# Zero-padded full-height query operand for the low-order score matmul in both self-attention layers, with extra SBUF taken from the DMA scratch

A Trainium2 kernel in Tile, reviewed for correctness before it was run.

## The reference

~~~python
import math
import jax, jax.numpy as jnp
from jax import lax
import numpy as np
D_MODEL = 1024
BATCH = 1
SEQ = 512
DEPTH = 2
N_MEM = 256
HEAD_DIM = 64
ROT_DIM = HEAD_DIM // 4
ROPE_THETA = 500000.0
EPS = 1e-6
NEG_INF = -1e30
N_MIXERS = 3
A_HEADS = D_MODEL // HEAD_DIM
A_WIDTH = A_HEADS * HEAD_DIM
A_PATTERNS = ((128, 1), (512, 4), (2048, 16))
A_BLOCK = 64
B_HEADS = D_MODEL // (2 * HEAD_DIM)
B_WIDTH = B_HEADS * 2 * HEAD_DIM
B_QBLOCK = 128
C_HEADS = D_MODEL // HEAD_DIM
C_KV_HEADS = max(1, C_HEADS // 8)
C_GROUP = C_HEADS // C_KV_HEADS
C_Q_WIDTH = C_HEADS * HEAD_DIM
C_KV_WIDTH = C_KV_HEADS * HEAD_DIM
C_RADIUS = 128
C_BLOCK = 128
X_HEADS = 4
X_HEAD_DIM = D_MODEL // X_HEADS
_FF_RAW = -(-8 * D_MODEL // 3)
D_FF = -(-_FF_RAW // 256) * 256
N_A = len(range(0, DEPTH, N_MIXERS))
N_B = len(range(1, DEPTH, N_MIXERS))
N_C = len(range(2, DEPTH, N_MIXERS))
kernel_name = "hybrid_dilated_diff_swa_encoder"
def rms_norm(x, g):
    xf = x.astype(jnp.float32)
    y = xf * lax.rsqrt(jnp.mean(xf * xf, axis=-1, keepdims=True) + EPS)
    return (y * g.astype(jnp.float32)).astype(x.dtype)
def split_heads(t, n):
    b, s, _ = t.shape
    return t.reshape(b, s, n, -1).transpose(0, 2, 1, 3)
def merge_heads(t):
    b, n, s, d = t.shape
    return t.transpose(0, 2, 1, 3).reshape(b, s, n * d)
def rope_tables(positions):
    inv_freq = ROPE_THETA ** (-jnp.arange(0, ROT_DIM, 2, dtype=jnp.float32) / ROT_DIM)
    ang = positions.astype(jnp.float32)[..., None] * inv_freq
    return jnp.cos(ang), jnp.sin(ang)
def apply_partial_rope(t, cos, sin):
    shape = (cos.shape[0],) + (1,) * (t.ndim - 3) + cos.shape[1:]
    c = cos.reshape(shape).astype(t.dtype)
    s = sin.reshape(shape).astype(t.dtype)
    half = ROT_DIM // 2
    t1, t2, rest = t[..., :half], t[..., half:ROT_DIM], t[..., ROT_DIM:]
    return jnp.concatenate([t1 * c - t2 * s, t2 * c + t1 * s, rest], axis=-1)
def banded_attention(q, k, v, radius, block, sink=None):
    L = q.shape[-2]
    nb = -(-L // block)
    pad = nb * block - L
    def pad_seq(t, lo, hi):
        return jnp.pad(t, [(0, 0)] * (t.ndim - 2) + [(lo, hi), (0, 0)])
    qb = pad_seq(q, 0, pad).reshape(q.shape[:-2] + (nb, block, q.shape[-1]))
    def band(t):
        tp = pad_seq(t, block, block + pad).reshape(t.shape[:-2] + (nb + 2, block, t.shape[-1]))
        return jnp.concatenate([tp[..., :-2, :, :], tp[..., 1:-1, :, :], tp[..., 2:, :, :]], axis=-2)
    kb, vb = band(k), band(v)
    s = jnp.einsum('...gnqd,...nkd->...gnqk', qb, kb,
                   preferred_element_type=jnp.float32) * (q.shape[-1] ** -0.5)
    qpos = jnp.arange(nb * block).reshape(nb, block, 1)
    kpos = (jnp.arange(nb)[:, None, None] - 1) * block + jnp.arange(3 * block)[None, None, :]
    valid = (jnp.abs(kpos - qpos) <= radius) & (kpos >= 0) & (kpos < L)
    s = jnp.where(valid, s, NEG_INF)
    m = jnp.max(s, axis=-1, keepdims=True)
    if sink is not None:
        sink = sink.astype(jnp.float32)
        m = jnp.maximum(m, sink)
    p = jnp.exp(s - m)
    denom = jnp.sum(p, axis=-1, keepdims=True)
    if sink is not None:
        denom = denom + jnp.exp(sink - m)
    o = jnp.einsum('...gnqk,...nkd->...gnqd', p.astype(v.dtype), vb,
                   preferred_element_type=jnp.float32) / denom
    lse = (m + jnp.log(denom))[..., 0]
    o = o.reshape(o.shape[:-3] + (nb * block, o.shape[-1]))[..., :L, :]
    lse = lse.reshape(lse.shape[:-2] + (nb * block,))[..., :L]
    return o, lse
def dilated_attention_mixer(u, w_in, w_out, cos, sin):
    b, s_len, _ = u.shape
    q, k, v = jnp.split(u @ w_in, 3, axis=-1)
    q = apply_partial_rope(split_heads(q, A_HEADS), cos, sin)
    k = apply_partial_rope(split_heads(k, A_HEADS), cos, sin)
    v = split_heads(v, A_HEADS)
    outs, lses = [], []
    for window, dil in A_PATTERNS:
        radius = window // (2 * dil)
        def by_residue(t):
            return t.reshape(b, A_HEADS, s_len // dil, dil, HEAD_DIM).swapaxes(2, 3)
        o, lse = banded_attention(by_residue(q)[..., None, :, :], by_residue(k), by_residue(v),
                                  radius, A_BLOCK)
        outs.append(o[..., 0, :, :].swapaxes(2, 3).reshape(b, A_HEADS, s_len, HEAD_DIM))
        lses.append(lse[..., 0, :].swapaxes(2, 3).reshape(b, A_HEADS, s_len))
    w = jax.nn.softmax(jnp.stack(lses), axis=0)
    o = jnp.einsum('pbhs,pbhsd->bhsd', w, jnp.stack(outs))
    return merge_heads(o).astype(u.dtype) @ w_out
def differential_attention_mixer(u, w_in, w_out, lam_q1, lam_k1, lam_q2, lam_k2, sub_g,
                                 cos, sin, layer_idx):
    b, s_len, _ = u.shape
    q, k, v = jnp.split(u @ w_in, 3, axis=-1)
    def qk_heads(t):
        return t.reshape(b, s_len, B_HEADS, 2, HEAD_DIM).transpose(0, 2, 3, 1, 4)
    q = apply_partial_rope(qk_heads(q), cos, sin)
    k = apply_partial_rope(qk_heads(k), cos, sin)
    v = split_heads(v, B_HEADS)
    lam_init = 0.8 - 0.6 * math.exp(-0.3 * layer_idx)
    f32 = jnp.float32
    lam = (jnp.exp(jnp.sum(lam_q1.astype(f32) * lam_k1.astype(f32)))
           - jnp.exp(jnp.sum(lam_q2.astype(f32) * lam_k2.astype(f32))) + lam_init)
    nqb = s_len // B_QBLOCK
    qb = q.reshape(b, B_HEADS, 2, nqb, B_QBLOCK, HEAD_DIM).transpose(3, 0, 1, 2, 4, 5)
    scale = HEAD_DIM ** -0.5
    def one_block(qblk):
        sc = jnp.einsum('bhcqd,bhckd->bhcqk', qblk, k, preferred_element_type=f32) * scale
        p = jax.nn.softmax(sc, axis=-1)
        a = p[:, :, 0] - lam * p[:, :, 1]
        return jnp.einsum('bhqk,bhkd->bhqd', a.astype(v.dtype), v, preferred_element_type=f32)
    o = lax.map(one_block, qb)
    o = o.transpose(1, 2, 0, 3, 4).reshape(b, B_HEADS, s_len, 2 * HEAD_DIM)
    o = rms_norm(o, sub_g) * (1.0 - lam_init)
    return merge_heads(o).astype(u.dtype) @ w_out
def windowed_gqa_sink_mixer(u, w_in, w_out, sink, cos, sin):
    b, s_len, _ = u.shape
    qkv = u @ w_in
    q = qkv[..., :C_Q_WIDTH]
    k = qkv[..., C_Q_WIDTH:C_Q_WIDTH + C_KV_WIDTH]
    v = qkv[..., C_Q_WIDTH + C_KV_WIDTH:]
    q = apply_partial_rope(split_heads(q, C_HEADS), cos, sin)
    k = apply_partial_rope(split_heads(k, C_KV_HEADS), cos, sin)
    v = split_heads(v, C_KV_HEADS)
    q = q.reshape(b, C_KV_HEADS, C_GROUP, s_len, HEAD_DIM)
    o, _ = banded_attention(q, k, v, C_RADIUS, C_BLOCK,
                            sink=sink.reshape(1, C_KV_HEADS, C_GROUP, 1, 1, 1))
    o = o.reshape(b, C_HEADS, s_len, HEAD_DIM)
    return merge_heads(o).astype(u.dtype) @ w_out
def memory_cross_attention(u, mem_n, wq, wkv, wo):
    q = split_heads(u @ wq, X_HEADS)
    k, v = jnp.split(mem_n @ wkv, 2, axis=-1)
    k = split_heads(k, X_HEADS)
    v = split_heads(v, X_HEADS)
    s = jnp.einsum('bhqd,bhkd->bhqk', q, k,
                   preferred_element_type=jnp.float32) * (X_HEAD_DIM ** -0.5)
    p = jax.nn.softmax(s, axis=-1)
    o = jnp.einsum('bhqk,bhkd->bhqd', p.astype(v.dtype), v)
    return merge_heads(o) @ wo
def swiglu_ffn(u, w_gate_up, w_down):
    g, up = jnp.split(u @ w_gate_up, 2, axis=-1)
    return (jax.nn.silu(g) * up) @ w_down
def setup_inputs(seed: int = 0) -> dict:
    key = jax.random.key(seed)
    ks = iter(jax.random.split(key, 32))
    def nrm(shape, scale):
        return jax.random.normal(next(ks), shape, jnp.float32) * scale
    def dense(shape):
        return nrm(shape, shape[-2] ** -0.5)
    def gain(shape):
        return 1.0 + nrm(shape, 0.05)
    x = nrm((BATCH, SEQ, D_MODEL), 1.0)
    mem = nrm((BATCH, N_MEM, D_MODEL), 1.0)
    offset = jax.random.randint(next(ks), (BATCH, 1), 0, 4096, dtype=jnp.int32)
    positions = jnp.arange(SEQ, dtype=jnp.int32)[None, :] + offset
    return {
        "x": x, "mem": mem, "positions": positions,
        "mix_pre_g": gain((DEPTH, D_MODEL)), "mix_post_g": gain((DEPTH, D_MODEL)),
        "mem_pre_g": gain((DEPTH, D_MODEL)), "mem_kv_g": gain((DEPTH, D_MODEL)),
        "mem_post_g": gain((DEPTH, D_MODEL)),
        "ffn_pre_g": gain((DEPTH, D_MODEL)), "ffn_post_g": gain((DEPTH, D_MODEL)),
        "a_w_in": dense((N_A, D_MODEL, 3 * A_WIDTH)), "a_w_out": dense((N_A, A_WIDTH, D_MODEL)),
        "b_w_in": dense((N_B, D_MODEL, 3 * B_WIDTH)), "b_w_out": dense((N_B, B_WIDTH, D_MODEL)),
        "b_lam_q1": nrm((N_B, HEAD_DIM), 0.1), "b_lam_k1": nrm((N_B, HEAD_DIM), 0.1),
        "b_lam_q2": nrm((N_B, HEAD_DIM), 0.1), "b_lam_k2": nrm((N_B, HEAD_DIM), 0.1),
        "b_sub_g": gain((N_B, 2 * HEAD_DIM)),
        "c_w_in": dense((N_C, D_MODEL, C_Q_WIDTH + 2 * C_KV_WIDTH)),
        "c_w_out": dense((N_C, C_Q_WIDTH, D_MODEL)),
        "c_sink": nrm((N_C, C_HEADS), 0.5),
        "x_wq": dense((DEPTH, D_MODEL, D_MODEL)), "x_wkv": dense((DEPTH, D_MODEL, 2 * D_MODEL)),
        "x_wo": dense((DEPTH, D_MODEL, D_MODEL)),
        "w_gate_up": dense((DEPTH, D_MODEL, 2 * D_FF)), "w_down": dense((DEPTH, D_FF, D_MODEL)),
    }
def reference(x, mem, positions, mix_pre_g, mix_post_g, mem_pre_g, mem_kv_g, mem_post_g,
              ffn_pre_g, ffn_post_g, a_w_in, a_w_out, b_w_in, b_w_out, b_lam_q1, b_lam_k1,
              b_lam_q2, b_lam_k2, b_sub_g, c_w_in, c_w_out, c_sink, x_wq, x_wkv, x_wo,
              w_gate_up, w_down):
    cos, sin = rope_tables(positions)
    h = x
    for i in range(DEPTH):
        kind, j = i % N_MIXERS, i // N_MIXERS
        u = rms_norm(h, mix_pre_g[i])
        if kind == 0:
            y = dilated_attention_mixer(u, a_w_in[j], a_w_out[j], cos, sin)
        elif kind == 1:
            y = differential_attention_mixer(u, b_w_in[j], b_w_out[j], b_lam_q1[j], b_lam_k1[j],
                                             b_lam_q2[j], b_lam_k2[j], b_sub_g[j], cos, sin, i)
        else:
            y = windowed_gqa_sink_mixer(u, c_w_in[j], c_w_out[j], c_sink[j], cos, sin)
        h = h + rms_norm(y, mix_post_g[i])
        u = rms_norm(h, mem_pre_g[i])
        y = memory_cross_attention(u, rms_norm(mem, mem_kv_g[i]), x_wq[i], x_wkv[i], x_wo[i])
        h = h + rms_norm(y, mem_post_g[i])
        u = rms_norm(h, ffn_pre_g[i])
        y = swiglu_ffn(u, w_gate_up[i], w_down[i])
        h = h + rms_norm(y, ffn_post_g[i])
    return h
_drawn_inputs = setup_inputs
def setup_inputs(seed=0):
    import zlib
    import numpy as np
    out = dict(_drawn_inputs(seed))
    spreads = {}
    factors = {}
    for name, (base, spread) in spreads.items():
        noise = np.random.default_rng([zlib.crc32(name.encode()), seed]).standard_normal(out[name].shape)
        drawn = base * np.exp(spread * noise) if base else spread * noise
        out[name] = __import__('jax').numpy.asarray(drawn.astype(out[name].dtype))
    for name, factor in factors.items():
        out[name] = (out[name] * factor).astype(out[name].dtype)
    return out
~~~

## The kernel before

This version passed the check below.

Parts that the change does not touch are left out, as marked.

~~~python
import math
import numpy as np
import concourse.bass as bass
from concourse import mybir
F32 = mybir.dt.float32
F32R = mybir.dt.float32r
BF16 = mybir.dt.bfloat16
I32 = mybir.dt.int32
AF = mybir.ActivationFunctionType
ALU = mybir.AluOpType
AX = mybir.AxisListType
P = 128
S = 512
D = 1024
NB = S // P
DK = D // P
FT = 22
NMEM = 256
EPS = 1e-6
NEG = -1e30
LAM_INIT = 0.8 - 0.6 * math.exp(-0.3)
TWO_PI = 2.0 * math.pi
def _chop(v, bits):
    m, e = math.frexp(v)
    s = 1 << bits
    return math.floor(m * s) / s * 2.0 ** e
C1 = _chop(TWO_PI, 11)
C2 = _chop(TWO_PI - C1, 11)
C3 = TWO_PI - C1 - C2
MAGIC = 1.5 * 2.0 ** 23
class Null:
    def __getattr__(self, name):
        return Null()
    def __call__(self, *a, **k):
        return Null()
class Trunk:
    def __init__(self, tc, t, stack):
        self.tc = tc
        self.t = t
        pool = stack.enter_context(tc.tile_pool(name="sb", bufs=1))
        psum = stack.enter_context(
            tc.tile_pool(name="ps", bufs=1, space=bass.MemoryType.PSUM)
        )
        def sb(name, shape, dt=F32):
            return pool.tile(shape, dt, name=name)
        self.h = [sb(f"h{b}", [P, D]) for b in range(NB)]
        self.uh = sb("uh", [P, DK, S], F32R)
        self.ul = sb("ul", [P, DK, S], F32R)
        self.pool = pool
        self.R = [pool.tile([P, 2, S], F32R, name=f"r{i}", tag=f"r{i}") for i in range(22)]
        self.raw = [sb(f"raw{i}", [P, D]) for i in range(2)]
        self.wh = [sb(f"wh{i}", [P, D], F32R) for i in range(3)]
        self.wl = [sb(f"wl{i}", [P, D], F32R) for i in range(3)]
        self.g = [sb(f"g{i}", [P, D]) for i in range(2)]
        self.f = [sb(f"f{i}", [P, S]) for i in range(10)]
        self.junk = sb("junk", [P, D], BF16)
        self.ident = sb("ident", [P, P])
        self.mask = sb("mask", [P, 896])
        self.rc = sb("rc", [P, S])
        self.rs = sb("rs", [P, S])
        self.small = sb("small", [P, 160])
        self.half = sb("mhalf", [P, 1])
        self.lam = sb("lam", [P, 1])
        self.gsub = sb("gsub", [P, 1])
        self.bank = [psum.tile([P, S], F32, name=f"bank{i}") for i in range(8)]
    def run(self):
        self.plan = []
        self.nc, self.planning = Null(), True
        self.emit()
        self.nc, self.planning = self.tc.nc, False
        self.emit()
    def reset(self):
        self.issued = self.loaded = self.taken = self.nring = 0
        self.busy = set()
        self.pinned = None
        self.rot = {}
        self.nsmall = 0
        self.clock = 0.0
        self.due = []
        self.mark = {}
        self.tbanks = self.bank[6:8]
        self.accs = self.bank[0:3]
        self.sbanks = self.bank[4:6]
    def pick(self, what, items):
        i = self.rot.get(what, 0)
        self.rot[what] = i + 1
        return items[i % len(items)]
    def stat(self, n):
        if self.nsmall + n > 160:
            self.nsmall = 0
        a = self.small[:, self.nsmall : self.nsmall + n]
        self.nsmall += n
        return a
    def accbank(self):
        return self.pick("acc", self.accs)
    def sbank(self):
        return self.pick("s", self.sbanks)
    def tbank(self):
        return self.pick("t", self.tbanks)
    def pin(self, on):
        if self.planning:
            return
        if on and self.pinned is None:
            self.pinned = self.tc.manual_schedule(engines={mybir.EngineType.PE})
            self.pinned.__enter__()
        if not on and self.pinned is not None:
            self.pinned.__exit__(None, None, None)
            self.pinned = None
    def later(self, delay, fn):
        self.due.append((self.clock + delay, len(self.due), fn))
    def tick(self, cost):
        self.clock += cost
        while self.due and min(self.due)[0] <= self.clock:
            d = min(self.due)
            self.due.remove(d)
            d[2]()
    def flush(self):
        while self.due:
            d = min(self.due)
            self.due.remove(d)
            d[2]()
    def drive(self, dense, att=None, rate=1.0):
        streams = [dense, att] if att is not None else [dense]
        need = [None] * len(streams)
        done = [0.0] * len(streams)
        live = [True] * len(streams)
        base = [None]
        stuck = 0
        def free(i):
            return live[i] and (need[i] is None or need[i]())
        def step(i):
            try:
                if i == 1 and self.PRIO and not self.planning:
                    with self.tc.high_priority(offset=self.PRIO):
# ... lines 135 to 161 left out
    def split(self, src, hi, lo):
        self.nc.scalar.activation(hi, src, AF.Copy)
        self.nc.vector.tensor_sub(lo, src, hi.bitcast(F32))
    def buffers(self, name):
# ... lines 166 to 168 left out
    def plain(self, i):
        return None if self.planning else self.pool.tile([P, D], F32, name=f"m{i}", tag=f"r{i}")
    def restore(self, i):
        if not self.planning:
            self.R[i] = self.pool.tile([P, 2, S], F32R, name=f"r{i}", tag=f"r{i}")
# ... lines 174 to 179 left out
    def issue(self):
        while not self.planning and self.issued < len(self.plan):
# ... lines 182 to 190 left out
            if i < 3:
                eng = self.START[i]
            self.nc.scalar.activation(hi, raw, AF.Copy)
            (self.nc.gpsimd if eng else self.nc.vector).tensor_tensor(
                lo, raw, hi.bitcast(F32), ALU.subtract
            )
# ... lines 197 to 219 left out
    def mean(self, ss, add=EPS):
        m = self.stat(1)
        self.nc.gpsimd.tensor_scalar(m, ss, 1.0 / D, add, ALU.mult, ALU.add)
        return m
    def rsqrt(self, m):
        q = self.stat(1)
        self.nc.gpsimd.tensor_tensor(q, m, self.half, ALU.pow)
        return q
    def transposes(self, u, hi, lo):
        nc = self.nc
        tb = self.tbank()
        for k in range(4):
            nc.tensor.transpose(
                tb[:, k * P : (k + 1) * P], u[:, k * P : (k + 1) * P], self.ident
            )
        tv = tb.rearrange("p (k t) -> p k t", k=4)
        nc.scalar.activation(hi, tv, AF.Copy)
        nc.vector.tensor_sub(lo, tv, hi.bitcast(F32))
    def norm_block(self, b, g, delay):
        h = self.h[b]
        ts = slice(b * P, (b + 1) * P)
        r = self.rsqrt(self.mean(self.square(h)))
        for j in range(2):
            js = slice(j * S, (j + 1) * S)
            u = self.pick("un", self.f[5:9])
            self.nc.vector.scalar_tensor_tensor(u, h[:, js], r, g[:, js], ALU.mult, ALU.mult)
            ks = slice(4 * j, 4 * j + 4)
            self.later(
                delay + 0.7 * j,
                lambda u=u, ks=ks: self.transposes(u, self.uh[:, ks, ts], self.ul[:, ks, ts]),
            )
    def feat(self, out, wh, wl, xh, xl, cols):
# ... lines 252 to 255 left out
        for k in range(DK):
            nc.tensor.matmul(out, wh[:, k], xh(k)[:, cols], start=k == 0, stop=False)
            nc.tensor.matmul(out, wh[:, k], xl(k)[:, cols], start=False, stop=False)
            nc.tensor.matmul(out, wl[:, k], xh(k)[:, cols], start=False, stop=k == DK - 1)
            yield cost
    def u_h(self, k):
# ... lines 262 to 264 left out
    def feats(self, items, halves=0, eng=0, guards=None):
        full = slice(0, S)
        if halves:
            ws = [self.weight(src, eng=eng) for src, _ in items[:halves]]
            banks = self.bank[0:halves]
            self.rot["acc"] = 0
            for c in (slice(0, 256), slice(256, 512)):
                if c.start:
                    self.flush()
# ... lines 274 to 287 left out
    def close(self, w, ktiles, act, ready, gpost, gnext, spares, between=None):
# ... lines 289 to 294 left out
        def mm(b, c, w, out):
            hi, lo = [x.rearrange("p (k n) -> p k n", k=2) for x in w[:2]]
            ts = slice(b * P, (b + 1) * P)
            for kk in range(2):
                k = 2 * c + kk
                ah, al = act(k)
                nc.tensor.matmul(out, ah[:, ts], hi[:, kk], start=k == 0, stop=False)
                nc.tensor.matmul(out, ah[:, ts], lo[:, kk], start=False, stop=False)
                nc.tensor.matmul(
                    out, al[:, ts], hi[:, kk], start=False, stop=k == ktiles - 1
                )
                yield 0.65
# ... lines 307 to 311 left out
            ws = []
            for c in range(nchunk - 1):
                ws.append(self.weight(w[0, c]))
                yield lambda c=c: ready(2 * c + 1)
                for b in early:
                    yield from mm(b, c, ws[c], banks[b])
            yield lambda: ready("scores")
            if between is not None:
                between()
            self.tbanks = self.bank[6:7]
            for c in range(nchunk - 1):
                for b in late:
                    yield from mm(b, c, ws[c], banks[b])
                if c == 0:
                    yield lambda: ready(ktiles - 1)
                self.used(ws[c][2])
            c = nchunk - 1
            wt = self.weight(w[0, c], *spares[0])
            for b in range(NB):
                yield from mm(b, c, wt, banks[b])
            self.used(wt[2])
        else:
            self.tbanks = self.bank[6:7]
            for c in range(nchunk):
                wt = self.weight(w[0, c])
                for b in range(NB):
                    yield from mm(b, c, wt, banks[b])
                self.used(wt[2])
        for b in range(NB):
            m0[b] = self.mean(self.square(banks[b]))
            nc.vector.tensor_mul(yg[b], banks[b], gpost()[:, :S])
        self.tbanks = self.bank[6:8]
        banks = [self.bank[i] for i in (3, 0, 4, 5)]
        last = []
        for c in range(nchunk):
            if c < nchunk - tail:
                wt = self.weight(w[1, c])
                for b in range(NB):
                    yield from mm(b, c, wt, banks[b])
                self.mark["n1", c] = self.clock
                self.used(wt[2])
                continue
            if c == nchunk - tail:
                self.pin(True)
            last.append((c, self.weight(w[1, c], *spares[1 + c - nchunk + tail])))
        for b in range(NB):
            for c, wt in last:
                yield from mm(b, c, wt, banks[b])
            if b == NB - 1:
                for c, wt in last:
                    self.used(wt[2])
            self.finish(b, banks[b], yg[b], m0[b], gpost(), gnext)
    def finish(self, b, bank, y0, m0, gpost, gnext):
        nc = self.nc
        y1 = self.f[4]
        ss = self.square(bank)
        nc.vector.tensor_mul(y1, bank, gpost[:, S:])
        r = self.rsqrt(self.mean(ss, m0))
        h = self.h[b]
        for j, y in enumerate((y0, y1)):
            js = slice(j * S, (j + 1) * S)
            nc.vector.scalar_tensor_tensor(h[:, js], y, r, h[:, js], ALU.mult, ALU.add)
            if gnext is None:
                nc.sync.dma_start(self.t["out"][b * P : (b + 1) * P, js], h[:, js])
        if gnext is not None:
            self.norm_block(b, gnext(), 5.5)
    def setup(self):
        nc, t = self.nc, self.t
        def x(b):
            nc.sync.dma_start(self.h[b], t["x"][b * P : (b + 1) * P, :])
        self.extra = [self.plain(i) for i in (4, 5, 6)]
        nc.vector.memset(self.half, -0.5)
        x(0)
        g = None
        for w in self.FIRST:
            if w == "g":
                g = self.gain(0, t["mix_pre_g"][0:1])
            elif w == "i":
                nc.sync.dma_start(self.ident, t["ident"])
            elif w in "123":
                x(int(w))
            else:
                self.fetch(self.loaded + 1)
        for w in "01w23":
            if w == "w":
                self.issue()
                continue
            b = int(w)
            self.norm_block(b, g, 0.0 if b < 2 else 1.5 * b)
            if b < 2:
                self.flush()
    DIRECT = (7,)
    START = (1, 0, 1)
    FIRST = "i1gww23www"
    def rope_tables(self):
        nc, t = self.nc, self.t
        n = 4 * 8
        pos = self.f[0][:, 0:4].bitcast(I32)
        nc.sync.dma_start(pos, t["positions"])
        inv = self.f[0][:, 8:16]
        nc.sync.dma_start(inv, t["inv"].to_broadcast([P, 8]))
        g = nc.vector
        posf = self.f[0][:, 16:20]
        g.tensor_copy(posf, pos)
        def tl(i):
            return self.f[1][:, i * n : (i + 1) * n]
        ang, kk, khi, klo, r, a, sn, cs = [tl(i) for i in range(8)]
        for b in range(4):
            g.tensor_scalar(ang[:, b * 8 : b * 8 + 8], inv, posf[:, b : b + 1], None, ALU.mult)
        g.tensor_scalar(kk, ang, 1.0 / TWO_PI, None, ALU.mult)
        g.tensor_scalar(kk, kk, MAGIC, None, ALU.add)
        g.tensor_scalar(kk, kk, MAGIC, None, ALU.subtract)
        g.tensor_scalar(khi, kk, 1.0 / 4096, None, ALU.mult)
        g.tensor_scalar(khi, khi, MAGIC, None, ALU.add)
        g.tensor_scalar(khi, khi, MAGIC, None, ALU.subtract)
        g.tensor_scalar(khi, khi, 4096.0, None, ALU.mult)
        g.tensor_tensor(klo, kk, khi, ALU.subtract)
        src = ang
        for c in (C1, C2, C3):
            for q in (khi, klo):
                g.tensor_scalar(a, q, c, None, ALU.mult)
                g.tensor_tensor(r, src, a, ALU.subtract)
                src = r
        lim = 3.1415925
        g.tensor_scalar(r, r, lim, -lim, ALU.min, ALU.max)
        nc.scalar.activation(sn, r, AF.Sin)
        g.tensor_scalar(a, r, -1.0, None, ALU.mult)
        g.tensor_tensor(a, a, r, ALU.max)
        g.tensor_scalar(a, a, -1.0, 0.5 * math.pi, ALU.mult, ALU.add)
        nc.scalar.activation(cs, a, AF.Sin)
        ex = [self.f[i].rearrange("p (b c) -> p b c", b=4) for i in (2, 3)]
        g.memset(ex[0], 1.0)
        g.memset(ex[1], 0.0)
        csv = cs.rearrange("p (b c) -> p b c", b=4)
        snv = sn.rearrange("p (b c) -> p b c", b=4)
        for e in (0, 64):
            for o in (0, 8):
                g.tensor_copy(ex[0][:, :, e + o : e + o + 8], csv)
            g.tensor_scalar(ex[1][:, :, e : e + 8], snv, -1.0, None, ALU.mult)
            g.tensor_copy(ex[1][:, :, e + 8 : e + 16], snv)
        def expand():
            for x, dst in zip(ex, (self.rc, self.rs)):
                tb = self.tbank()
                for b in range(4):
                    nc.tensor.transpose(tb[:, b * P : (b + 1) * P], x[:, b], self.ident)
                nc.vector.tensor_copy(dst, tb)
        self.later(6.0, expand)
    def lambdas(self):
        nc, t = self.nc, self.t
        v = self.f[4][:, 0:256]
        nc.sync.dma_start(v, t["lam"].to_broadcast([P, 256]))
        nc.sync.dma_start(self.gsub, t["sub_g"])
        pr = self.f[4][:, 256:384]
        v4 = v.rearrange("p (a b c) -> p a b c", a=2, b=2)
        nc.vector.tensor_mul(
            pr.rearrange("p (a c) -> p a c", a=2), v4[:, :, 0], v4[:, :, 1]
        )
        s = self.stat(2)
        nc.vector.tensor_reduce(s, pr.rearrange("p (a c) -> p a c", a=2), AX.X, ALU.add)
        e = self.stat(2)
        nc.scalar.activation(e, s, AF.Exp)
        d = self.stat(1)
        nc.vector.tensor_sub(d, e[:, 1:2], e[:, 0:1])
        nc.vector.tensor_scalar(self.lam, d, LAM_INIT, None, ALU.subtract)
        nc.vector.tensor_scalar(self.gsub, self.gsub, 1.0 - LAM_INIT, None, ALU.mult)
    SWAP = [(i ^ 8) if i < 16 else i for i in range(32)]
    def rope(self, bank):
        nc = self.nc
        x, xs = self.pick("rope", [(self.f[4], self.f[5]), (self.f[6], self.f[7])])
        nc.vector.stream_shuffle(xs, bank, self.SWAP)
        nc.vector.tensor_mul(x, bank, self.rc)
        nc.gpsimd.tensor_tensor(xs, xs, self.rs, ALU.mult)
        nc.gpsimd.tensor_tensor(x, x, xs, ALU.add)
        return x
    def stacks(self, p):
        return self.R[16 + 2 * (p % 2)], self.R[17 + 2 * (p % 2)], self.R[20][:, p % 2]
    def half_copies(self, src, st, swap):
        for e in (0, 1):
            a, o = slice(64 * e, 64 * e + 64), slice(64 - 64 * e, 128 - 64 * e)
            self.nc.sync.dma_start(
                st[o if swap else a, e].bitcast(F32), src[a].bitcast(F32)
            )
    def q_stack(self, p, bank):
        nc = self.nc
        st = self.stacks(p)[0]
        hi, lo = self.R[21][:, 0], self.R[21][:, 1]
        x = self.rope(bank)
        if p in self.DIRECT:
            for e in (0, 1):
                a, o = slice(64 * e, 64 * e + 64), slice(64 - 64 * e, 128 - 64 * e)
                nc.scalar.activation(st[a, e], x[a], AF.Copy, scale=0.125)
                nc.vector.scalar_tensor_tensor(
                    st[o, e], x[a], 0.125, st[a, e].bitcast(F32), ALU.mult, ALU.subtract
                )
            self.mark["q", p] = self.clock
            return
        nc.scalar.activation(hi, x, AF.Copy, scale=0.125)
        self.half_copies(hi, st, False)
        nc.vector.scalar_tensor_tensor(
            lo, x, 0.125, hi.bitcast(F32), ALU.mult, ALU.subtract
        )
        self.half_copies(lo, st, True)
        self.mark["q", p] = self.clock
    def k_stack(self, p, bank):
        nc = self.nc
        _, st, kl = self.stacks(p)
        hi = self.R[21][:, 0]
        x = self.rope(bank)
        nc.scalar.activation(hi, x, AF.Copy)
        self.half_copies(hi, st, False)
        self.half_copies(hi, st, True)
        nc.vector.tensor_sub(kl, x, hi.bitcast(F32))
        self.mark["k", p] = self.clock
    def v_tiles(self, j):
        return self.R[8 + 2 * (j % 2) : 10 + 2 * (j % 2)]
    def v_quarter(self, j, src, hd, eng=0):
        nc = self.nc
        banks = [self.accbank() for _ in range(2)]
        ws = [self.weight(src[kc], eng=eng) for kc in range(2)]
        for b in range(NB):
            out = banks[b // 2][:, (b % 2) * 256 : (b % 2) * 256 + 256]
            ts = slice(b * P, (b + 1) * P)
            for k in range(DK):
                hi, lo = [w.rearrange("p (k n) -> p k n", k=4)[:, k % 4] for w in ws[k // 4][:2]]
                uh, ul = self.uh[:, k, ts], self.ul[:, k, ts]
                nc.tensor.matmul(out, uh, hi, start=k == 0, stop=False)
                nc.tensor.matmul(out, uh, lo, start=False, stop=False)
                nc.tensor.matmul(out, ul, hi, start=False, stop=k == DK - 1)
                yield 0.33
                if b == NB - 1 and k % 4 == 3:
                    self.used(ws[k // 4][2])
        for i in range(2):
            v = self.v_tiles(j)[i].rearrange("p b (n s d) -> p b n s d", s=2, d=hd)
            a = banks[i].rearrange("p (b n d) -> p b n d", b=2, d=hd)
            for kb in range(2):
                nc.scalar.activation(v[:, kb, :, 0], a[:, kb], AF.Copy)
                nc.vector.tensor_sub(v[:, kb, :, 1], a[:, kb], v[:, kb, :, 0].bitcast(F32))
        self.mark["v", j] = self.clock
    def scores(self, bank, p, e, qb):
        nc = self.nc
        qs, ks, kl = self.stacks(p)
        ts = slice(qb * P, (qb + 1) * P)
        a = slice(64 * e, 64 * e + 64)
        nc.tensor.matmul(bank, qs[:, e, ts], ks[:, e], start=True, stop=False)
        nc.tensor.matmul(bank, qs[a, e, ts], kl[a], start=False, stop=True)
    def p_views(self, pt, qb):
        o = slice((qb % 2) * P, (qb % 2) * P + P)
        return [x.rearrange("p a (b t) -> p (a b) t", b=2)[:, :, o] for x in pt]
    def scale_rows(self, where, x, r):
        nc = self.nc
        if where == "a":
            nc.scalar.activation(x, x, AF.Copy, scale=r)
        elif where == "v":
            nc.vector.tensor_scalar(x, x, r, None, ALU.mult)
        else:
            nc.gpsimd.tensor_tensor(x, x, r.to_broadcast(list(x.shape)), ALU.mult)
    def soft_a(self, p, e, qb):
        nc = self.nc
        sb = self.sbank()
        self.scores(sb, p, e, qb)
        x = self.pick("p", self.f[0:4])
        nm, su, rs = self.stat(1), self.stat(1), self.stat(1)
        m0 = 384 - P * qb
        nc.vector.tensor_tensor_reduce(
            x, sb, self.mask[:, m0 : m0 + S], -1.0, 3.0e38, ALU.add, ALU.min, nm
        )
        nc.scalar.activation(x, x, AF.Exp, bias=nm, scale=-1.0, accum_out=su)
        nc.vector.reciprocal(rs, su)
        self.scale_rows(self.NORM_A[qb], x, rs)
        return x
    def soft_b(self, p, qb):
        nc = self.nc
        nm, su, rs = self.stat(2), self.stat(2), self.stat(2)
        xs = self.pick("p", [self.f[0:2], self.f[2:4]])
        for e in (0, 1):
            sb = self.sbank()
            self.scores(sb, p, e, qb)
            c = slice(e, e + 1)
            nc.vector.tensor_reduce(nm[:, c], sb, AX.X, ALU.max, negate=True)
            nc.scalar.activation(xs[e], sb, AF.Exp, bias=nm[:, c], accum_out=su[:, c])
            yield 0.43
        nc.vector.reciprocal(rs, su)
        rl = self.stat(1)
        nc.vector.tensor_mul(rl, rs[:, 1:2], self.lam)
        self.scale_rows(self.NORM_B[qb], xs[1], rl)
        nc.vector.scalar_tensor_tensor(
            xs[0], xs[0], rs[:, 0:1], xs[1], ALU.mult, ALU.add
        )
        return xs[0]
    def pt_pair(self, i):
        return self.R[12:14] if i % 2 == 0 else self.R[14:16]
    def pair_ready(self, p, lag):
        m = self.mark
        return (
            ("k", p) in m
            and ("q", p) in m
            and ("v", p // 2) in m
            and (p < 7 or "mem" in m)
            and self.clock >= max(m["k", p], m["q", p]) + lag
        )
    def pv_a(self, p, e, half, pt):
        nc = self.nc
        pv = self.bank[3]
        v = self.v_tiles(p // 2)
        n = (2 * p + e) % 4
        out = pv[:, half * 256 : half * 256 + 256]
        for kb in range(4):
            w = v[kb // 2][:, kb % 2, n * P : n * P + P]
            for s in (0, 1):
                m = pt[s].rearrange("p a (b t) -> p (a b) t", b=2)[:, kb]
                nc.tensor.matmul(out, w, m, start=kb == 0 and s == 0, stop=kb == 3 and s == 1)
        yield 0.87
        if half and e:
            self.mark["w", p] = self.clock
        if half:
            o32 = self.f[9]
            a = slice(64 * e, 64 * e + 64)
            tmp = self.f[8]
            nc.scalar.activation(tmp[a], pv[64:128], AF.Copy)
            nc.vector.tensor_add(o32[a], pv[0:64], tmp[a])
            if e:
                self.split(o32, self.R[p][:, 0], self.R[p][:, 1])
                self.mark["o", p] = self.clock
    def pv_b(self, p, half, pt):
# ... lines 636 to 640 left out
        for kb in range(4):
            w = v[kb // 2][:, kb % 2, n * 256 : n * 256 + 256]
            hi, lo = [x.rearrange("p a (b t) -> p (a b) t", b=2)[:, kb] for x in pt]
            nc.tensor.matmul(out, w[:, :P], hi, start=kb == 0, stop=False)
            nc.tensor.matmul(out, w[:, :P], lo, start=False, stop=False)
            nc.tensor.matmul(out, w[:, P:], hi, start=False, stop=kb == 3)
        yield 1.3
        if half:
# ... lines 649 to 651 left out
            def rest():
                ms = self.tbank()
                nc.tensor.matmul(ms, self.ones, sq, start=True, stop=True)
                rt = self.stat(16)
                nc.vector.transpose(r, ms)
                nc.gpsimd.tensor_scalar(
                    rt, r.rearrange("p (b c) -> p b c", c=32)[:, :, 0], EPS, None, ALU.add
                )
                nc.gpsimd.tensor_tensor(rt, rt, self.half.to_broadcast([P, 16]), ALU.pow)
                nc.vector.transpose(
                    r.rearrange("p (b c) -> p b c", c=32),
# ... lines 663 to 745 left out
    ORDER = "v0 k1 p2 v1 p3 p4 v2 p5 m p6 v3 p7"
    ENG = (1, 0)
    NORM_A = "vpva"
    NORM_B = "aaap"
# ... lines 750 to 757 left out
    def mem_T(self):
        for b, m in enumerate(self.mem):
            ts = slice(b * P, (b + 1) * P)
            for j in range(2):
                hi, lo = [
                    self.R[self.MEM[s][j]].rearrange("p a (b t) -> p (a b) t", b=2)[:, :, ts]
                    for s in (0, 1)
                ]
# ... lines 766 to 769 left out
    MEM = ((8, 9), (16, 17))
# ... lines 771 to 775 left out
    def x_kv(self, hd, wk, wv, vt=None):
# ... lines 777 to 780 left out
        for c in range(2):
            hi, lo, i = self.weight(wk[2 * hd + c])
            yield from self.feat(
                kb[:, c * 256 : c * 256 + 256], hi, lo,
                lambda k: self.memr(0, k), lambda k: self.memr(1, k), slice(0, 256),
            )
            self.used(i)
# ... lines 788 to 790 left out
        for b in range(2):
            out = vb[:, b * 256 : b * 256 + 256]
            ts = slice(b * P, (b + 1) * P)
            for k in range(DK):
                hi, lo = [w.rearrange("p (k n) -> p k n", k=4)[:, k % 4] for w in ws[k // 4][:2]]
                mh, ml = self.memr(0, k)[:, ts], self.memr(1, k)[:, ts]
                nc.tensor.matmul(out, mh, hi, start=k == 0, stop=False)
                nc.tensor.matmul(out, mh, lo, start=False, stop=False)
                nc.tensor.matmul(out, ml, hi, start=False, stop=k == DK - 1)
                yield 0.33
                if b == 1 and k % 4 == 3:
# ... lines 802 to 806 left out
    def x_q(self, hd, wq):
        nc = self.nc
        def evac(i):
            hi, lo = self.q_tiles(hd)[i][:, 0], self.q_tiles(hd)[i][:, 1]
            def fn(bank):
                nc.scalar.activation(hi, bank, AF.Copy, scale=1.0 / 16)
                nc.vector.scalar_tensor_tensor(
                    lo, bank, 1.0 / 16, hi.bitcast(F32), ALU.mult, ALU.subtract
# ... lines 815 to 825 left out
    def x_soft(self, hd, half):
        nc = self.nc
        kt, _ = self.kv_tiles(hd)
        q = self.q_tiles(hd)
        sb = self.sbank()
        for i in range(2):
            qb = 2 * half + i
            ts = slice(qb * P, (qb + 1) * P)
            out = sb[:, i * 256 : i * 256 + 256]
            for c in range(2):
                kh, kl = [kt[:, s, c * 256 : c * 256 + 256] for s in (0, 1)]
                nc.tensor.matmul(out, q[c][:, 0, ts], kh, start=c == 0, stop=False)
                nc.tensor.matmul(out, q[c][:, 0, ts], kl, start=False, stop=False)
                nc.tensor.matmul(out, q[c][:, 1, ts], kh, start=False, stop=c == 1)
        x = self.pick("xp", self.f[0:4])
        nm, su, rs = self.stat(2), self.stat(2), self.stat(2)
        sv = sb.rearrange("p (i k) -> p i k", i=2)
        xv = x.rearrange("p (i k) -> p i k", i=2)
        nc.vector.tensor_reduce(nm, sv, AX.X, ALU.max, negate=True)
        for i in range(2):
            nc.scalar.activation(
# ... lines 847 to 852 left out
    def x_trans(self, xv):
        nc = self.nc
        tb = self.tbank()
        for kb in range(2):
            for i in range(2):
                o = kb * 256 + i * P
                nc.tensor.transpose(tb[:, o : o + P], xv[:, i, kb * P : kb * P + P], self.ident)
        pt = self.pick("xpt", self.R[19:21])
        self.split(tb, pt[:, 0], pt[:, 1])
        return pt
    def x_pv(self, hd, half, pt):
# ... lines 864 to 866 left out
        for c in range(2):
            out = pv[:, c * 256 : c * 256 + 256]
            for kb in range(2):
                vo = kb * 256 + c * P
                vh, vl = [vt[:, s, vo : vo + P] for s in (0, 1)]
                ph, pl = [pt[:, s, kb * 256 : kb * 256 + 256] for s in (0, 1)]
                nc.tensor.matmul(out, vh, ph, start=kb == 0, stop=False)
                nc.tensor.matmul(out, vh, pl, start=False, stop=False)
                nc.tensor.matmul(out, vl, ph, start=False, stop=kb == 1)
        hs = slice(half * 256, half * 256 + 256)
        for c in range(2):
            o = self.R[2 * hd + c]
# ... lines 879 to 914 left out
    XORDER = "k2 q1 k3 q2 q3"
# ... lines 916 to 934 left out
    def emit(self):
# ... lines 936 to 946 left out
        G = {}
# ... lines 948 to 1023 left out
                    self.close(
                        t["down"][i], FT, a_act, None, get("ffn_post_g"),
                        get("mix_pre_g") if i == 0 else None, ffn_spares,
                    ),
                )
            )
        self.flush()
        self.pin(False)
    EARLY = 2
    READY = 1.0
    PRIO = 200
    RATE = (1.0, 1.0, 0.4)
def feature_tiles(w):
    k, n = w.shape
    return w.reshape(DK, P, n // P, P).transpose(2, 1, 0, 3).reshape(n // P, P, DK * P)
def quarter_tiles(w):
    return (
        w.reshape(2, 4, P, 4, 256).transpose(3, 0, 2, 1, 4).reshape(4, 2, P, 4 * 256)
    )
def row_tiles(w):
    k = w.shape[0]
    return (
        w.reshape(k // 256, 2, P, 2, S).transpose(3, 0, 2, 1, 4).reshape(2, k // 256, P, 2 * S)
    )
def alternate(a, b):
    return np.stack([a, b], 1).reshape((2 * a.shape[0],) + a.shape[1:])
def constants():
    x = np.arange(896)[None, :] - 384
    d = np.arange(P)[:, None] - x
    c = (
        (np.abs(d) <= 64).astype(np.int64)
        + ((np.abs(d) <= 256) & (d % 4 == 0))
        + (d % 16 == 0)
    )
    mask = np.where(c > 0, np.log(np.maximum(c, 1)), NEG).astype(np.float32)
    inv = (
        np.float32(500000.0) ** (-np.arange(0, 16, 2, dtype=np.float32) / np.float32(16))
    ).astype(np.float32)
    return {"mask": mask, "inv": inv[None, :], "ident": np.eye(P, dtype=np.float32)}
def layout(i):
    i = {k: np.asarray(v) for k, v in i.items()}
    r = {
        "x": i["x"][0],
        "mem": i["mem"][0],
        "positions": i["positions"].reshape(NB, P).T,
    }
    for n in ("mix_pre_g", "mix_post_g", "mem_pre_g", "mem_kv_g", "mem_post_g", "ffn_pre_g", "ffn_post_g"):
        r[n] = i[n]
    for n in "ab":
        w = i[f"{n}_w_in"][0]
        r[f"{n}_qk"] = alternate(feature_tiles(w[:, :D]), feature_tiles(w[:, D : 2 * D]))
        r[f"{n}_v"] = quarter_tiles(w[:, 2 * D :])
        r[f"{n}_out"] = row_tiles(i[f"{n}_w_out"][0])
    r["lam"] = np.concatenate([i[f"b_lam_{n}"] for n in ("q1", "k1", "q2", "k2")], 1)
    r["sub_g"] = i["b_sub_g"].reshape(P, 1)
    r["x_wq"] = np.stack([feature_tiles(w) for w in i["x_wq"]])
    r["x_wk"] = np.stack([feature_tiles(w[:, :D]) for w in i["x_wkv"]])
    r["x_wv"] = np.stack([quarter_tiles(w[:, D:]) for w in i["x_wkv"]])
    r["x_wo"] = np.stack([row_tiles(w) for w in i["x_wo"]])
    ff = FT * P
    r["gate_up"] = np.stack(
        [alternate(feature_tiles(w[:, :ff]), feature_tiles(w[:, ff:])) for w in i["w_gate_up"]]
    )
    r["down"] = np.stack([row_tiles(w) for w in i["w_down"]])
    r.update(constants())
    return {k: np.ascontiguousarray(v) for k, v in r.items()}
def kernel(**inputs):
    from contextlib import ExitStack
    import concourse.bacc as bacc
    import concourse.tile as tile
    from concourse.bass_utils import run_bass_kernel_spmd
    arrays = layout(inputs)
    nc = bacc.Bacc("TRN2", target_bir_lowering=False, num_devices=1)
    t = {
        k: nc.dram_tensor(f"in_{k}", v.shape, mybir.dt.from_np(v.dtype), kind="ExternalInput").ap()
        for k, v in arrays.items()
    }
    t["out"] = nc.dram_tensor("out", (S, D), F32, kind="ExternalOutput").ap()
    with tile.TileContext(nc, schedule_with_timeline_sim=True) as tc, ExitStack() as stack:
        Trunk(tc, t, stack).run()
    r = run_bass_kernel_spmd(nc, [{f"in_{k}": v for k, v in arrays.items()}], core_ids=[0])
    return np.asarray(r.results[0]["out"]).reshape(1, S, D)
~~~

## The change

Each attention score is the sum of a stacked hi/lo product and a correction from the query's high part times the key's low part. The correction used a 64-row slice of the array; this version runs it over all 128 rows. Two persistent tiles `qz` hold the query's high part for one head of the pair in its own 64 rows and zeros in the other 64, so the whole of `kl` can stream against them. The zeros are written once in `setup`, `q_stack` fills the live halves, and the dynamic DMA scratch is cut to 1024 bytes to make room.

~~~diff
--- before.py
+++ after.py
@@ -58,8 +58,9 @@
         self.mask = sb("mask", [P, 896])
         self.rc = sb("rc", [P, S])
         self.rs = sb("rs", [P, S])
         self.small = sb("small", [P, 160])
+        self.qz = [sb(f"qz{i}", [P, 2, S], F32R) for i in range(2)]
         self.half = sb("mhalf", [P, 1])
         self.lam = sb("lam", [P, 1])
         self.gsub = sb("gsub", [P, 1])
         self.bank = [psum.tile([P, S], F32, name=f"bank{i}") for i in range(8)]
@@ -380,8 +381,11 @@
         def x(b):
             nc.sync.dma_start(self.h[b], t["x"][b * P : (b + 1) * P, :])
         self.extra = [self.plain(i) for i in (4, 5, 6)]
         nc.vector.memset(self.half, -0.5)
+        for z in self.qz:
+            nc.gpsimd.memset(z[64:128, 0].bitcast(F32), 0.0)
+            nc.gpsimd.memset(z[0:64, 1].bitcast(F32), 0.0)
         x(0)
         g = None
         for w in self.FIRST:
             if w == "g":
@@ -493,21 +497,24 @@
             )
     def q_stack(self, p, bank):
         nc = self.nc
         st = self.stacks(p)[0]
+        sz = self.qz[p % 2]
         hi, lo = self.R[21][:, 0], self.R[21][:, 1]
         x = self.rope(bank)
         if p in self.DIRECT:
             for e in (0, 1):
                 a, o = slice(64 * e, 64 * e + 64), slice(64 - 64 * e, 128 - 64 * e)
                 nc.scalar.activation(st[a, e], x[a], AF.Copy, scale=0.125)
+                nc.scalar.activation(sz[a, e], x[a], AF.Copy, scale=0.125)
                 nc.vector.scalar_tensor_tensor(
                     st[o, e], x[a], 0.125, st[a, e].bitcast(F32), ALU.mult, ALU.subtract
                 )
             self.mark["q", p] = self.clock
             return
         nc.scalar.activation(hi, x, AF.Copy, scale=0.125)
         self.half_copies(hi, st, False)
+        self.half_copies(hi, sz, False)
         nc.vector.scalar_tensor_tensor(
             lo, x, 0.125, hi.bitcast(F32), ALU.mult, ALU.subtract
         )
         self.half_copies(lo, st, True)
@@ -550,11 +557,10 @@
     def scores(self, bank, p, e, qb):
         nc = self.nc
         qs, ks, kl = self.stacks(p)
         ts = slice(qb * P, (qb + 1) * P)
-        a = slice(64 * e, 64 * e + 64)
         nc.tensor.matmul(bank, qs[:, e, ts], ks[:, e], start=True, stop=False)
-        nc.tensor.matmul(bank, qs[a, e, ts], kl[a], start=False, stop=True)
+        nc.tensor.matmul(bank, self.qz[p % 2][:, e, ts], kl, start=False, stop=True)
     def p_views(self, pt, qb):
         o = slice((qb % 2) * P, (qb % 2) * P + P)
         return [x.rearrange("p a (b t) -> p (a b) t", b=2)[:, :, o] for x in pt]
     def scale_rows(self, where, x, r):
@@ -1092,9 +1098,11 @@
     import concourse.bacc as bacc
     import concourse.tile as tile
     from concourse.bass_utils import run_bass_kernel_spmd
     arrays = layout(inputs)
-    nc = bacc.Bacc("TRN2", target_bir_lowering=False, num_devices=1)
+    nc = bacc.Bacc(
+        "TRN2", target_bir_lowering=False, num_devices=1, dynamic_dma_scratch_size=1024
+    )
     t = {
         k: nc.dram_tensor(f"in_{k}", v.shape, mybir.dt.from_np(v.dtype), kind="ExternalInput").ap()
         for k, v in arrays.items()
     }
~~~

## The check

The check is the build for the chip, then a run in the instruction-level simulator with its race detector on. The run must end, and the outputs must be finite and agree with the reference within bounds. The ways it can end:

A. it passes
B. a data race: two accesses to the same memory (SBUF, PSUM or DRAM) that nothing orders, a PSUM bank conflict among them
C. a semaphore race: a wait that different increments can meet, or an increment or clear that is not ordered with a wait and can change what the wait sees
D. deadlock or hang: instructions wait on each other for ever, whether the build finds the cycle, the simulator stops, or the run times out
E. NaN or inf turns up in an output or on the way
F. wrong values: finite, but they differ from the reference by more than the check allows
G. a read of memory that was never written or still holds another tile's data, or an access out of bounds
H. the build refuses the kernel: no space, an operand or instruction that the hardware rules do not allow, or a check of the builder such as low-precision accumulation
I. the chip stops the program with an error

## The review, before the run

**SBUF space.** Bytes per partition for the tiles in `__init__` before the change:
- `h` 16384, `uh` and `ul` 32768, `R` 90112
- `raw` 8192, `wh` and `wl` 24576, `g` 8192, `f` 20480
- `junk` 2048, `ident` 512, `mask` 3584, `rc` and `rs` 4096, `small` 640
- three one-column tiles, about 96 after padding

The total is about 211680. The Trainium skill's SBUF page gives 224 KiB active per partition less a 16 KiB descriptor scratch, or 212992, so the old version fitted with about 1.3 KB to spare. `qz` adds 2 × 4096 = 8192, giving 219872, which would not fit under the old limit. With `dynamic_dma_scratch_size=1024` the limit becomes 228352. Any hidden allocation already fitted under 212992, and 212992 + 8192 = 221184 still fits.

**Smaller scratch.** The Trainium skill's DMA page places only the software descriptor rings in that carveout; DMAs issued from SP do not use it. Every visible `dma_start` is on `nc.sync`. `fetch`, `gain` and the memory load are left out, so a gpsimd DMA there cannot be excluded, but nothing shown suggests one.

**Coverage of `qz`.** The memsets write `z[64:128, 0]` and `z[0:64, 1]`. `half_copies(hi, sz, False)` writes `st[a, e]` with `a` = 0:64 for e=0 and 64:128 for e=1. Together these cover all 128 partitions of both planes. For p=7 (`DIRECT`), `nc.scalar.activation(sz[a, e], x[a], ...)` fills the same halves. Both parities are zeroed by the loop over `self.qz`. Nothing visible writes the zero halves later, and `qz` is not part of the `R` tiles that `plain` and `restore` recycle.

**Values.** `sz[a, e]` equals `st[a, e]`, the rounded hi part with scale 0.125. `kl` is written over all partitions by `tensor_sub(kl, x, hi.bitcast(F32))`, so the foreign half is finite and contributes zero. The sum remains hi·hi + lo·hi + hi·lo. Layer 1 uses the same `scores` through `soft_b`.

**Shapes.** The stationary operand is [128, 128], the moving operand [128, 512] and the output one bank. The `start` and `stop` flags are unchanged. The removed local `a` has no other use in `scores`.

**Ordering.** `qz[p % 2]` rotates with the same parity and program points as `R[16 + 2 * (p % 2)]`. Tile orders these pairs from their overlaps:
- memset before matmul
- DMA or activation before matmul
- old `scores` reads before the pair p+2 rewrite
- reads of `R[21][:, 0]` by the two extra DMAs before its next overwrite

No semaphore is hand-written. The two new DMAs per non-direct pair are ordinary tracked SP transfers.

**Deadlock.** The `qz` tiles have their own names, like `h0` to `h3`, and one allocation each, so no slot waits on another. Under `pin`, PE follows emission order, and each `q_stack` producer is emitted before the `scores` call that reads it, so no cycle forms.

**Planning pass.** `z[64:128, 0].bitcast(F32)` slices a real tile while `nc` is `Null`. `half_copies` already does this with `st`.

**Operand rules.** The memsets start at partitions 0 and 64, span 64 partitions and touch SBUF only. The new activations keep input and output on the same partitions.

**Least trusted place.** `nc.gpsimd.memset(z[64:128, 0].bitcast(F32), 0.0)` gives a float32r matmul operand a compute-engine producer with an F32 output. Elsewhere in the visible code, compute producers of such operands write F32R directly; only the DMA copies go through `bitcast(F32)`. A builder check that float32r operands come from rounding producers could object even though zero is exact. The accepted `st[...].bitcast(F32)` copies show that F32-typed writes into these tiles are not refused outright. The reduced scratch value is the second doubt, and also falls under H.

Chances: A 77%, B 2%, C 1%, D 2%, E 1%, F 2%, G 2%, H 12%, I 1%.

Forecast: A.

## The result

The version passed the check. It also gave the right result on a Trainium2 chip.

## Which parts matter

Each of these was run through the same check:

- the change without its part at lines 384 to 384 (from `x(0)`) of the kernel before: read memory that it had not written, or went out of bounds ("RuntimeError: Attempt to read data for sbuf tensor qz0_115 (id: 56) accessed memory that's partially uninitialized")
- the change without its part at lines 554 to 1096 (from `a = slice(64 * e, 64 * e + 64)`) of the kernel before: was refused by the build ("ValueError: Not enough space for pool "sb" with 214.71875 kb per partition, max_allocated=0 in MemoryType.SB. There was 207.8740234375 kb per partition left /   Pool allocated at kernel.py:40 /   line 1109, in kernel: with tile.TileContext(nc, schedule_with_timeline_sim=True) as tc, ExitStack() as stack:")

## Why

**Room in SBUF.** The review's count for the pool was 219872 bytes per partition. The build with the lines from 554 to 1096 left out printed 214.71875 kb, which is the same 219872 bytes, against 207.8740234375 kb (212863 bytes) left. The pool was 7009 bytes too large, and the 8192 bytes of the two `qz` tiles account for that. That run left out both the `scores` edit and the new `Bacc` arguments. It is `dynamic_dma_scratch_size=1024` that bears on space, since the `scores` edit allocates nothing. With it the pool fits, as the passing build shows. The exact new limit was never printed. If the default scratch is 16384 bytes and all of the difference goes to the pool, the limit is about 228223; that figure is not run.

**The zero halves.** The second matmul now reads all 128 partitions: `nc.tensor.matmul(bank, self.qz[p % 2][:, e, ts], kl, start=False, stop=True)`. `half_copies(hi, sz, False)` writes only partitions 0 to 63 of plane 0 and 64 to 127 of plane 1. The other halves come solely from the memsets `z[64:128, 0]` and `z[0:64, 1]`. With the memsets left out, the simulator stopped on a read of `qz0_115` that was "partially uninitialized". So the reads do reach those halves, and in the full version the memsets cover them. Swapping the two partition ranges, or passing `True` to the new `half_copies`, would leave half a plane unwritten or put the data in the other head's rows (not run).

**Zero times the other head.** The foreign half of `kl` is multiplied by zero, so it must be finite. `nc.vector.tensor_sub(kl, x, hi.bitcast(F32))` writes `kl` over all partitions before a score reads it. The live half of `qz` is the same rounded value as `st[a, e]`: a copy of `hi`, or for pair 7 the same activation with `scale=0.125` on the same input. The old matmul took `qs[a, e, ts]` against `kl[a]`; the new one adds only zero products to that sum.

**Which pair owns the tile.** `sz = self.qz[p % 2]` in `q_stack` and `self.qz[p % 2]` in `scores` follow the parity of `stacks(p)`. The new tile is therefore written and read at the same points of the emitted program as the stack that already worked. Tile orders memset, copy, matmul and the rewrite by pair p+2 from their overlaps. With a single `qz` for both parities, a `q_stack` emitted before the last scores of the preceding pair would replace that pair's operand (not run).

**Extra reads of the staging tile.** `self.half_copies(hi, sz, False)` adds two DMAs that read `R[21][:, 0]`. They are tracked like the two already there, so the next write of that plane waits for them. The race detector found nothing.

**Dtype.** The memsets write an F32 view of an F32R tile that feeds a matmul. The build accepted it.

**What stays open.** The runs do not show how small the scratch may be before something fails, nor whether parts of the program that are left out issue DMAs that use it. No timing is shown, so nothing here says the full-height matmul is faster. The parity of `qz` and the direct path for pair 7 were not tested by leaving them out.

## On a chip

The Trainium skill's page on debugging hangs says that too many descriptors for the SBUF carveout on the Pool queue can hang a kernel, so a simulator pass alone may not settle a scratch cut to 1024 bytes; whether the simulator models that limit is not shown. This version also gave the right result on a Trainium2 chip, which answers it for this kernel and this input only.

## The review in hindsight

The forecast was right. Two steps decided it, and runs confirmed both. The byte count, "giving 219872, which would not fit under the old limit", matches the builder's 214.71875 kb exactly. The coverage argument, "Together these cover all 128 partitions of both planes", is what the run without the memsets tests: it fails on an uninitialised read of `qz0`.

The old limit was put at 212992 bytes, while the tool printed 207.8740234375 kb, or 212863. The 129 bytes did not matter with a pool 7009 bytes over the old limit and a scratch cut of about 15 KB, but they would in a tighter fit.

The least trusted place, the F32 memset of a float32r operand, proved harmless. The 12% on H, which also covered the reduced scratch, was a fair price for a builder rule that no visible line settled.

## What to carry to other kernels

When a matmul is widened from a partition slice to all rows, list who writes every row of both operands: padding rows need an explicit zero, and the rows they multiply need finite data. Leaving out the zeroing here gave a read of partly uninitialised memory. When a tile is added to a nearly full SBUF pool, add up bytes per partition against the builder's limit, because the 8 KiB added here was refused with the default DMA scratch. That scratch holds the descriptor rings of DMAs issued from gpsimd, so look for such DMAs before cutting it. Give a companion tile the same rotation index as the tile it shadows.
